# A change to a kernel

A Trainium2 kernel in raw Bass. Each change is traced through the code before it is run; then its result is given, and at the end why.

## The inputs

From the reference program:

~~~python
D_MODEL = 1024
BATCH = 1
SEQ = 512
DEPTH = 1
CHUNK = 64
POOL_GROUPS = 4
POOL_WINDOWS = (2, 4, 8, 16)
POOL_WIDTH = D_MODEL // 2
POOL_GROUP_DIM = POOL_WIDTH // POOL_GROUPS
SB_HEAD_DIM = 64
SB_HEADS = D_MODEL // 128
SB_WIDTH = SB_HEADS * SB_HEAD_DIM
SB_BLOCK = 128
MEM_LEN = 256
X_HEADS = 4
X_HEAD_DIM = D_MODEL // 16
X_WIDTH = X_HEADS * X_HEAD_DIM
N_BRANCHES = 3
D_FF = -(-8 * D_MODEL // (3 * 256)) * 256
RMS_EPS = 1e-6
IN_WIDTH = POOL_WIDTH + 3 * SB_WIDTH + X_WIDTH + N_BRANCHES * D_MODEL
DEPTH_2 = 2
N_MIXERS = 2
N_HGRN_LAYERS = (DEPTH_2 + 1) // 2
N_MLA_LAYERS = DEPTH_2 // 2
HGRN_EXPAND = 128
HGRN_HEADS = D_MODEL // HGRN_EXPAND
HGRN_VDIM = D_MODEL // HGRN_HEADS
HGRN_CHUNK = 64
MLA_HEADS = D_MODEL // 128
MLA_NOPE = 128
MLA_ROPE = 64
MLA_QK_HEAD = MLA_NOPE + MLA_ROPE
MLA_V_HEAD = 128
MLA_Q_LORA = D_MODEL // 4
MLA_KV_LORA = D_MODEL // 4
ROPE_THETA = 10000.0
Q_BLOCK = 128
D_FF_2 = 2816
FFN_CONV = 3
_drawn_inputs = setup_inputs
def setup_inputs(seed=0):
    out = dict(first_inputs(seed))
    for name, value in second_inputs(seed + 1).items():
        if name != "x":
            out[name + "_2"] = value
    return out
def setup_inputs(seed=0):
    import zlib
    import numpy as np
    out = dict(_drawn_inputs(seed))
    spreads = {}
    factors = {'pool_scale': 3.601,
     'norm_mem': 8.0,
     'norm_mix_post': 3.002,
     'norm_ffn_pre': 2.834,
     'norm_ffn_post': 4.221,
     'norm_mix_2': 5.392,
     'norm_ffn_2': 4.335,
     'hgrn_out_norm_2': 7.423,
     'mla_q_a_norm_2': 8.0,
     'mla_kv_a_norm_2': 8.0,
     'mla_q_norm_2': 8.0,
     'mla_k_norm_2': 8.0,
     'ffn_conv_b_2': 8.0}
    for name, (base, spread) in spreads.items():
        noise = np.random.default_rng([zlib.crc32(name.encode()), seed]).standard_normal(out[name].shape)
        drawn = base * np.exp(spread * noise) if base else spread * noise
        out[name] = __import__('jax').numpy.asarray(drawn.astype(out[name].dtype))
    for name, factor in factors.items():
        out[name] = (out[name] * factor).astype(out[name].dtype)
    return out
~~~

## The kernel

This version passes the check below. Parts that the changes do not touch are left out, as marked.

~~~python
from contextlib import ExitStack
import numpy as np
import concourse.bass as bass
from concourse import mybir
P = 128
S = 512
D = 1024
KD = D // P
M = 256
FF = 2816
NFF = FF // P
GROUPS = (12, NFF - 12)
# ... lines 13 to 15 left out
TILE = S
# ... lines 17 to 35 left out
_COLS = (
    ("g_mix_pre", 8), ("g_mem", 8), ("eps", 1), ("ones", 128), ("ident", 128), ("pool_scale", 4), ("g_mix_post", 8), ("g_ffn_pre", 8), ("g_ffn_post", 8),
# ... lines 38 to 52 left out
    def mark(self, *event):
        self.n += 1
        assert self.table.setdefault(event, self.n) == self.n, event
        return self.sem, 1
    def at(self, *event):
        return self.sem, self.table[event] if self.counted else 0
class NoInstruction:
    def then_inc(self, sem, by):
        return self
# ... lines 62 to 71 left out
    def wait_ge(self, sem, value):
        if self.real and self.met.get(id(sem), 0) < value:
            self.met[id(sem)] = value
            self.op.wait_ge(sem, value)
# ... lines 76 to 79 left out
class Memory:
    def __init__(self, nc, ctx):
# ... lines 82 to 93 left out
        self.ss = sb("sum_of_squares", TILE)
# ... lines 95 to 100 left out
        self.T = Signal(sem("s_tensor_done"))
        self.A = Signal(sem("s_scalar_done"))
        self.V = Signal(sem("s_vector_done"))
# ... lines 104 to 117 left out
    def col(self, name, k=0, n=1):
        c = COL[name] + k
        return self.par[:, c:c + n]
# ... lines 121 to 130 left out
    def sq_tile(self, k, width=TILE):
        return self.sq[:, k * TILE:k * TILE + width]
# ... lines 133 to 152 left out
def unit_of(m, *event):
    return m.U.table[event] - 1
def high_to(m, s, u):
    while s.unit <= min(u, m.n_units - 1):
        high(m, s)
# ... lines 158 to 162 left out
def products(m, t, out, base, pairs, start=True, stop=True):
    for n, (blk, xh, xl) in enumerate(pairs):
        c = base + blk * P
        t.op.matmul(out, m.wh[:, c:c + P], xh, start=start and n == 0, stop=False, skip_group_check=True)
        t.op.matmul(out, m.wl[:, c:c + P], xh, start=False, stop=False, skip_group_check=True)
        ins = t.op.matmul(out, m.wh[:, c:c + P], xl, start=False, stop=stop and n == len(pairs) - 1,
                          skip_group_check=True)
# ... lines 170 to 187 left out
def tokens(ap, half):
    return ap[:, half[0] * HALF:(half[0] + 1) * HALF] if half else ap
def pe_wide(m, t, kb, events, xh, xl, bank=None, half=()):
    bank = bank or m.gb
    sl = slice(kb * TILE, (kb + 1) * TILE)
    for b in range(WIDE):
        base = take_unit(m, t, b)
        ins = products(m, t, tokens(bank(b), half), base, [(kb, tokens(xh[:, sl], half), tokens(xl[:, sl], half))],
# ... lines 196 to 200 left out
def pe_sum_over_partitions(m, t, event, out, src):
    t.op.matmul(out, m.col("ones", 0, P), src, start=True, stop=True).then_inc(*m.T.mark(*event))
# ... lines 203 to 206 left out
def pe_split_sum(m, t, event, out, ones, parts):
    for n, x in enumerate(parts):
        ins = t.op.matmul(out, ones, x, start=n == 0, stop=n == 1, skip_group_check=True)
# ... lines 210 to 213 left out
def act_square(m, s, stage, j, src, width=TILE):
    if j == 0:
        s.op.activation(m.ss[:, 0:width], src, ACT.Square).then_inc(*m.A.mark(stage, "square", j))
        return
    if j > 2:
        s.wait_ge(*m.V.at(stage, "sum", j - 2))
    s.op.activation(m.sq_tile(j % 2, width), src, ACT.Square).then_inc(*m.A.mark(stage, "square", j))
# ... lines 221 to 227 left out
def dve_square_sum(m, v, stage, j, width=TILE):
    if j == 0:
        return
    v.wait_ge(*m.A.at(stage, "square", j))
    if j > 1:
        v.wait_ge(*m.V.at(stage, "sum", j - 1))
    v.op.tensor_tensor(m.ss[:, 0:width], m.ss[:, 0:width], m.sq_tile(j % 2, width), ALU.add)\
        .then_inc(*m.V.mark(stage, "sum", j))
# ... lines 236 to 243 left out
    for kb, half in pieces(stage):
# ... lines 245 to 247 left out
        pe_wide(m, t, kb, events, m.nh, m.nl, half=half)
# ... lines 249 to 254 left out
def square_place(m, j):
    return (m.ss[:, :], m.sq_tile(1), m.sq_tile(0))[j] if j < 3 else m.big_tile(j)
def pe_total_of_squares(m, t, stage):
    for j in range(VECTOR_SUMS + 1, KD):
        t.wait_ge(*m.A.at(stage, "square", j))
        t.op.matmul(m.ab(3), m.col("ones", 0, P), square_place(m, j), start=j == VECTOR_SUMS + 1, stop=False,
                    skip_group_check=True)
    t.wait_ge(*m.V.at(stage, "sum", VECTOR_SUMS))
    t.op.matmul(m.ab(3), m.col("ones", 0, P), m.ss[:, :], start=False, stop=True, skip_group_check=True)\
        .then_inc(*m.T.mark(stage, "total"))
def pe_norm_total(m, t, stage):
    t.wait_ge(*m.V.at(stage, "sum", KD - 1))
    pe_sum_over_partitions(m, t, (stage, "total"), m.ab(3), m.ss[:, :])
def act_norm_start(m, s, stage, first):
    first = unit_of(m, *first)
    high_to(m, s, first + WIDE + (3 if stage == "ffn0" else 1))
    s.tables(LOGEXP)
    s.wait_ge(*m.T.at(stage, "total"))
    act_rstd(m, s, (stage, "rstd"), m.rstd[:, :], m.ab(3), D)
    if not stage.startswith("ffn"):
        high_to(m, s, first + 2 * WIDE - (stage == "hgrn"))
# ... lines 276 to 281 left out
def pe_keep_busy(m, t, bank, widths):
    for w in widths:
        t.op.matmul(bank[:, 0:w], m.col("ones", 0, P), m.col("levels", 0, w), start=True, stop=True)
# ... lines 285 to 315 left out
def pe_memory_total(m, t):
    t.wait_ge(*m.V.at("mem", "sum", KD - 1))
    pe_sum_over_partitions(m, t, ("mem", "total"), m.ab(2, M), m.sq_tile(0, M))
# ... lines 319 to 327 left out
def act_start(m, s):
# ... lines 329 to 333 left out
    def squares(stage):
        for j in range(KD):
            (src, _, _), _ = start_tile(m, stage, j)
            if stage == "in" and j == KD // 2:
                s.wait_ge(*m.V.at("mem", "sum", KD - 1))
            s.op.activation(start_square(m, stage, j), src, ACT.Square).then_inc(*m.A.mark(stage, "square", j))
    s.tables(LOGEXP)
    s.wait_ge(m.s_raw[0], 16)
    for half in range(2):
# ... lines 343 to 351 left out
    high_to(m, s, 4)
    highs("in", (0, 1))
    high_to(m, s, 6)
# ... lines 355 to 358 left out
    s.wait_ge(*m.T.at("mem", "total"))
    act_rstd(m, s, ("mem", "rstd"), m.rstd2[:, 0:M], m.ab(2, M), D)
def dve_start(m, v):
# ... lines 362 to 370 left out
    def sums(stage, out):
        for j in range(1, KD):
            v.wait_ge(*m.A.at(stage, "square", j))
            if j > 1:
                v.wait_ge(*m.V.at(stage, "sum", j - 1))
            v.op.tensor_tensor(out, out if j > 1 else start_square(m, stage, 0), start_square(m, stage, j), ALU.add)\
                .then_inc(*m.V.mark(stage, "sum", j))
# ... lines 378 to 390 left out
    sums("mem", m.sq_tile(0, M))
    lows("in", range(4, KD))
    sums("in", m.ss[:, :])
# ... lines 394 to 407 left out
def pool_tiles(m, g):
    p, a, b = (m.sq_tile(0), m.sq_tile(1), m.ss[:, :]) if g % 2 else (m.big_tile(16), m.big_tile(17), m.rstd2)
# ... lines 410 to 413 left out
def pe_pool(m, t, g):
    bank = pool_bank(g)
    *_, src, _ = pool_tiles(m, g)
    t.wait_ge(*m.V.at("pool", "mixed", g))
# ... lines 418 to 432 left out
def dve_pool(m, v, g, between):
# ... lines 434 to 438 left out
    elif g:
        v.wait_ge(*m.T.at("in", "total"))
# ... lines 441 to 443 left out
    for k in range(g + 1):
        w = 1 << k
        v.op.tensor_copy(dst[:, 0:w], src[:, 0:w])
        v.op.tensor_tensor(dst[:, w:S], src[:, w:S], src[:, 0:S - w], ALU.add).then_inc(*m.V.mark("pool", "sum", g, k))
        if k == 0:
            between()
        v.wait_ge(*m.V.at("pool", "sum", g, k))
# ... lines 451 to 454 left out
    v.op.scalar_tensor_tensor(out=src, in0=src, scalar=1.0 / (2 << g), in1=p, op0=ALU.mult, op1=ALU.subtract)\
        .then_inc(*m.V.mark("pool", "mixed", g))
# ... lines 457 to 459 left out
def pe_cross(m, t):
# ... lines 461 to 469 left out
    def scores(tb):
        if tb:
            t.wait_ge(*m.A.at("cross", "exp", tb - 1))
        for h in range(4):
            r, tile = 64 * (h % 2), h // 2
            ins = t.op.matmul(m.ab(h % 2, M, (h // 2) * M), xq[r:r + 64, tile * TILE + tb * P:tile * TILE + (tb + 1) * P],
                              keys[r:r + 64, tile * M:(tile + 1) * M], start=h < 2, stop=h >= 2, skip_group_check=True)
# ... lines 477 to 498 left out
    for j in range(2):
        for h in (2 * j, 2 * j + 1):
            k, r = (h % 2) * 2 + h // 2, 64 * (h % 2)
            for mb in range(2):
                ins = t.op.matmul(m.a_bank[r:r + 64, j * 512:(j + 1) * 512],
                                  vals[:, j * M + mb * P + r:j * M + mb * P + r + 64],
                                  pt[:, (2 * k + mb) * TILE:(2 * k + mb + 1) * TILE], start=mb == 0, stop=mb == 1,
                                  skip_group_check=True)
# ... lines 507 to 524 left out
def act_cross(m, s):
# ... lines 526 to 534 left out
    for tb in range(TB):
# ... lines 536 to 542 left out
        if tb:
            probs(tb - 1)
            high_to(m, s, unit_of(m, "pool", tb) + SLOTS)
            act_pool(m, s, tb - 1)
    probs(TB - 1)
    high_to(m, s, unit_of(m, "stick", "q", 0) + SLOTS)
# ... lines 549 to 553 left out
    for u in range(2):
        if u:
            high_to(m, s, unit_of(m, "stick", "k", 0) + SLOTS)
# ... lines 557 to 648 left out
def pe_stick_scores(m, t, i, hh):
# ... lines 650 to 660 left out
    for kb in (0, 1, 3, 2):
        out, sl = zb[:, ZOFF[kb]:ZOFF[kb] + S - kb * P], slice(kb * P, (kb + 1) * P)
        t.op.matmul(out, keys[:, sl], queries[:, kb * P:S], start=kb != 3, stop=False, skip_group_check=True)
        t.op.matmul(out, keys[:, sl], m.ql[:, kb * P:S], start=False, stop=False, skip_group_check=True)
    for kb in range(TB):
        ins = t.op.matmul(zb[:, ZOFF[kb]:ZOFF[kb] + P], ident, mask, start=False, stop=False, skip_group_check=True)
    ins.then_inc(*m.T.mark("stick", "scores", i, hh))
def pe_stick_suffix(m, t, i, hh):
# ... lines 669 to 671 left out
    for x in stick_split(m):
        for kb in range(TB):
            for j in range(kb, TB):
                o = ZOFF[kb] + (j - kb) * P
                ins = t.op.matmul(zb[:, o:o + S - j * P], neg_tri if j == kb else neg_ones, x[:, ZOFF[j]:ZOFF[j] + S - j * P],
                                  start=False, stop=False, skip_group_check=True)
    ins.then_inc(*m.T.mark("stick", "suffix", i, hh))
def pe_stick_values(m, t, i):
# ... lines 680 to 682 left out
    for kb in range(TB):
        for hh in range(2):
            r, x = 64 * hh, lg[hh]
            ins = t.op.matmul(m.a_bank[r:r + 64, 3 * 512 + kb * P:4 * 512], vtok[:, kb * P + r:kb * P + r + 64],
                              x[:, ZOFF[kb]:ZOFF[kb] + S - kb * P], start=kb == 0, stop=kb == 3, skip_group_check=True)
# ... lines 688 to 691 left out
    for half in range(2):
# ... lines 693 to 753 left out
def act_stick(m, s, i):
    vtok = stick_tiles(m)[3]
    keep = [m.rstd2, m.ss[:, :]]
    first = unit_of(m, "stick", "v", i) - 2
# ... lines 758 to 761 left out
    def gate2(half):
        s.wait_ge(*m.V.at("stick", "gate2", i, half))
        s.op.activation(m.sq_tile(half), m.sq_tile(half), ACT.Sigmoid).then_inc(*m.A.mark("stick", "gate2", i, half))
    high_to(m, s, first + (4 if i else 3))
# ... lines 766 to 769 left out
    high_to(m, s, first + 5)
# ... lines 771 to 774 left out
    high_to(m, s, first + 6)
# ... lines 776 to 780 left out
    high_to(m, s, first + 7)
    gate2(0)
    high_to(m, s, first + 8)
    act_stick_weights(m, s, i, 0)
    high_to(m, s, first + 9)
# ... lines 786 to 789 left out
    high_to(m, s, first + 10)
# ... lines 791 to 796 left out
def dve_stick(m, v, i):
# ... lines 798 to 800 left out
    keep = [m.rstd2, m.ss[:, :]]
# ... lines 802 to 811 left out
    def gate2(half):
        v.wait_ge(*m.U.at("stick", "gate2", i, half))
        dve_scaled(m, v, m.sq_tile(half), m.gb(1)).then_inc(*m.V.mark("stick", "gate2", i, half))
        v.wait_ge(*m.A.at("stick", "gate2", i, half))
        v.wait_ge(*m.A.at("cross", "kept", 7))
        v.op.tensor_tensor(y(half), y(half), m.sq_tile(half), ALU.mult).then_inc(*m.V.mark("stick", "gated", i, half))
# ... lines 818 to 860 left out
def act_merge(m, s):
    for j in range(0, KD, 2):
        for n in range(2):
            high(m, s)
            s.tables(SIGMOID)
            s.wait_ge(*m.V.at("merge", "gate", j + n))
            s.op.activation(m.sq_tile(n), m.sq_tile(n), ACT.Sigmoid).then_inc(*m.A.mark("merge", "gate", j + n))
            if j == 0 and n == 0:
                act_stick_out(m, s, 3)
        high(m, s)
        for n in range(2):
            s.wait_ge(*m.V.at("merged", "all", j + n))
            s.op.activation(m.high_tile(j + n), m.big_tile(j + n), ACT.Copy).then_inc(*m.A.mark("merge", "high", j + n))
def dve_merge(m, v):
    for j in range(0, KD, 2):
        for n in range(2):
            v.wait_ge(*m.U.at("merge", "gate", j + n))
            if j:
                v.wait_ge(*m.V.at("merged", "all", j - 2 + n))
            dve_scaled(m, v, m.sq_tile(n), m.gb(n)).then_inc(*m.V.mark("merge", "gate", j + n))
            if j == 0 and n == 0:
                dve_stick_low_out(m, v, 3)
        for n in range(2):
            y = m.big_tile(j + n)
            v.wait_ge(*(m.U if n else m.T).at("merge", "out", j + n))
            v.wait_ge(*m.A.at("merge", "gate", j + n))
            v.op.tensor_tensor(m.sq_tile(n), m.sq_tile(n), m.gb(2 + n), ALU.mult)\
                .then_inc(*m.V.mark("merge", "gated", j + n))
            v.wait_ge(*m.V.at("merge", "gated", j + n))
            v.wait_ge(*m.V.at("merged", j + n))
            v.op.tensor_tensor(y, y, m.sq_tile(n), ALU.add).then_inc(*m.V.mark("merged", "all", j + n))
            v.wait_ge(*m.A.at("merge", "high", j + n))
            v.op.tensor_tensor(m.high_tile(j + n + 8), y, m.high_tile(j + n).bitcast(F32), ALU.subtract)\
                .then_inc(*m.V.mark("merge", "low", j + n))
def mixed_bank(m, j):
    return m.ab(j) if j < WIDE else m.gb(j % 4)
def pe_project_mix(m, t):
    hi, lo = m.bigr[:, 0:8 * TILE], m.bigr[:, 8 * TILE:16 * TILE]
    for kb in range(KD):
        t.wait_ge(*m.V.at("merge", "low", kb))
        pe_wide(m, t, kb, [("mixed", j) for j in range(WIDE)], hi, lo, m.ab)
    for j in range(WIDE, KD - 1):
        t.wait_ge(*(m.V.at("merge", "gate", 2 + j) if 3 < j < 6 else m.V.at("merge", "gated", 7 if j == 3 else 6)))
        pe_tile(m, t, ("mixed", j), mixed_bank(m, j), hi, lo)
    base = take_unit(m, t)
    for half in range(2):
        t.wait_ge(*m.A.at("mixed", "kept", 0 if half else 3))
        for kb in range(KD):
# ... lines 909 to 918 stand in the diff
    if stage == "mixed":
        return tokens(m.ab(2) if half else m.ab(3), (half,))
    return tokens(m.gb(2) if half else m.gb(0), (half,))
# ... lines 922 to 927 stand in the diff
    s.op.activation(tokens(m.sq_tile(1), (half,)), src, ACT.Square).then_inc(*m.A.mark(stage, "square", KD - 1, half))
def act_half_rstd(m, s, stage, half):
    s.tables(LOGEXP)
    s.wait_ge(*m.T.at(stage, "total", half))
    act_rstd(m, s, (stage, "rstd", half), tokens(m.rstd2, (half,)), half_total(m, stage, half), D)
def dve_half_sum(m, v, stage, half):
    out = tokens(m.ss[:, :], (half,))
    v.wait_ge(*m.A.at(stage, "square", KD - 1, half))
    v.wait_ge(*m.V.at(stage, "sum", KD - 2))
    v.op.tensor_tensor(out, out, tokens(m.sq_tile(1), (half,)), ALU.add).then_inc(*m.V.mark(stage, "sum", KD - 1, half))
def act_project_mix(m, s):
    first = unit_of(m, "mixed", 0)
    s.tables(LOGEXP)
    high_to(m, s, first + WIDE)
    for j in range(KD - 1):
        f = m.big_tile(j)
        high_to(m, s, first + SLOTS + j)
        if j == 0:
            s.wait_ge(*m.V.at("merge", "low", 7))
        s.wait_ge(*m.U.at("mixed", j))
        s.op.activation(f, mixed_bank(m, j), ACT.Copy).then_inc(*m.A.mark("mixed", "kept", j))
        s.wait_ge(*m.A.at("mixed", "kept", j))
        act_square(m, s, "mixed", j, f)
    s.wait_ge(*m.T.at("mixed", KD - 1, 0))
    act_half_square(m, s, "mixed", 0, last_mixed(m, 0))
    act_half_rstd(m, s, "mixed", 0)
    s.wait_ge(*m.U.at("mixed", KD - 1))
    act_half_square(m, s, "mixed", 1, last_mixed(m, 1))
# ... lines 956 to 964 stand in the diff
    late = fourth_unit(m, stage)
    for n, (j, half) in enumerate(pieces(stage)):
        src, hi, _ = residual_tile(m, j)
        s.wait_ge(*m.V.at(stage, "residual", j, *half))
        s.op.activation(tokens(hi, half), tokens(src, half), ACT.Identity, scale=m.col(gain, j))\
            .then_inc(*m.A.mark(*piece_event(stage, "high", j, half)))
        if n == 0 and stage == "ffn0":
            act_half_rstd(m, s, before, 1)
        if stage == "hgrn" and j >= GPSIMD_LOWS:
            s.op.activation(scaled_tile(m, j), src, ACT.Identity, scale=m.col(gain, j))\
                .then_inc(*m.A.mark(stage, "scaled", j))
        if stage == "hgrn" and half != (0,):
            s.op.activation(square_place(m, j), src, ACT.Square).then_inc(*m.A.mark(stage, "square", j))
        elif half != (0,) and j < 3:
            act_square(m, s, stage, j, src)
        if j == (4 if stage == "ffn0" else 2):
            high_to(m, s, late)
    if stage == "ffn0":
        for j in range(3, KD):
            act_square(m, s, stage, j, residual_tile(m, j)[0])
def dve_branch(m, v, before, stage, j, half, post_gain):
    h, f = tokens(residual_tile(m, j)[0], half), tokens(branch_tile(m, stage, j), half)
    for n in half or (0, 1):
        v.wait_ge(*m.A.at(before, "rstd", n))
    v.op.scalar_tensor_tensor(out=f, in0=f, scalar=m.col(post_gain, j), in1=tokens(m.rstd2, half), op0=ALU.mult,
                              op1=ALU.mult).then_inc(*m.V.mark(stage, "branch", j, *half))
    v.wait_ge(*m.V.at(stage, "branch", j, *half))
    v.op.tensor_tensor(h, h, f, ALU.add).then_inc(*m.V.mark(stage, "residual", j, *half))
def dve_last_branch(m, v, post_gain):
    j, h, f = KD - 1, residual_tile(m, KD - 1)[0], m.big_tile(KD - 1)
    for half in ((0,), (1,)):
        v.op.scalar_tensor_tensor(out=tokens(f, half), in0=last_mixed(m, *half), scalar=m.col(post_gain, j),
                                  in1=tokens(m.rstd2, half), op0=ALU.mult, op1=ALU.mult)\
            .then_inc(*m.V.mark("ffn0", "branch", j, *half))
    v.wait_ge(*m.V.at("ffn0", "branch", j, 1))
    v.op.tensor_tensor(h, h, f, ALU.add).then_inc(*m.V.mark("ffn0", "residual", j))
def dve_post_norm(m, v, before, stage, post_gain, gain):
    todo = pieces(stage)
    def low(j, half):
        if stage == "hgrn" and j >= GPSIMD_LOWS:
            return
        src, hi, lo = (tokens(x, half) for x in residual_tile(m, j))
        v.wait_ge(*m.A.at(*piece_event(stage, "high", j, half)))
        v.op.scalar_tensor_tensor(out=lo, in0=src, scalar=m.col(gain, j), in1=hi.bitcast(F32), op0=ALU.mult,
                                  op1=ALU.subtract).then_inc(*m.V.mark(*piece_event(stage, "low", j, half)))
    if stage == "ffn0":
        low(*todo[0])
    for n, (j, half) in enumerate(todo):
        if stage == "ffn0" and n == 0:
            continue
        if stage == "ffn0" and j == KD - 1:
            dve_last_branch(m, v, post_gain)
        else:
            dve_branch(m, v, before, stage, j, half, post_gain)
        if n > (stage == "ffn0"):
            low(*todo[n - 1])
    low(*todo[-1])
    if stage == "ffn0":
        dve_unit_low(m, v, fourth_unit(m, stage))
    if stage == "hgrn":
        for j in range(1, VECTOR_SUMS + 1):
            v.wait_ge(*m.A.at(stage, "square", j))
            if j > 1:
                v.wait_ge(*m.V.at(stage, "sum", j - 1))
            v.op.tensor_tensor(m.ss[:, :], m.ss[:, :], square_place(m, j), ALU.add).then_inc(*m.V.mark(stage, "sum", j))
    else:
        for j in range(1, KD):
            dve_square_sum(m, v, stage, j)
def fourth_unit(m, stage):
# ... lines 1034 to 1040 stand in the diff
    v.wait_ge(m.s_lo, u)
    v.op.tensor_tensor(m.wl[:, sl], m.raw[:, sl], m.wh[:, sl].bitcast(F32), ALU.subtract).then_inc(m.s_lo, 1)
def ffn_first(n, g, idx, half):
    return g == 0 and 2 * idx + half < WIDE
def ffn_bank(m, n, g, idx, half):
    return m.ab(half) if n == 0 and g == 0 and idx == 2 else m.gb(2 * (idx % 2) + half)
def ffn_operand(m, idx):
    return m.high_tile(idx), m.high_tile(idx + 12)
def ffn_y(m, n, idx, half):
    return m.ab(2 * (idx % 2) + half) if n else m.big_tile(8 + 2 * (idx % 2) + half)
def ffn_gate(m, idx):
    return m.big_tile(8 + 2 * (idx % 2))
def ffn_product(m, n, idx):
    return ffn_y(m, n, idx, 1) if n else ffn_gate(m, idx)
def pe_down_bank_free(m, t, n, g, b):
    stage, count = f"ffn{n}", GROUPS[g]
    if b < 4:
        t.wait_ge(*m.V.at(stage, "scaled", g, count - 2 + b // 2, b % 2))
    elif n:
        t.wait_ge(*m.V.at(stage, "low", g, count - 2 + (b - 4) // 2))
    elif g:
        t.wait_ge(*m.A.at(stage, "kept", 0, b))
    else:
        t.wait_ge(*m.A.at(stage, "rstd"))
def pe_ffn(m, t, n):
    stage = f"ffn{n}"
    pe_norm_start(m, t, stage, [(stage, "up", 0, k // 2, k % 2) for k in range(WIDE)])
    for g, count in enumerate(GROUPS):
        for idx in range(count):
            for half in range(2):
                b = 2 * (idx % 2) + half
                if ffn_first(n, g, idx, half):
                    continue
                if idx == 2 and n == 0 and g == 0:
                    t.wait_ge(*m.V.at(stage, "residual", KD - 1))
                elif idx > 1:
                    t.wait_ge(*m.V.at(stage, "scaled", g, 0 if idx == 4 and n == 0 and g == 0 else idx - 2, half))
                elif g and n == 0:
                    t.wait_ge(*m.A.at(stage, "kept", 0, b))
                elif g:
                    t.wait_ge(*m.V.at(stage, "residual", 0, b))
                out = ffn_bank(m, n, g, idx, half)
                if n == 0 and g == 0 and (idx, half) == (2, 0):
                    pe_tile(m, t, (stage, "up", g, idx, half), out, m.nh, m.nl, (0, 1, 2))
                    pe_norm_total(m, t, stage)
                    pe_tile(m, t, (stage, "up", g, idx, half), out, m.nh, m.nl, (3,))
                else:
                    pe_tile(m, t, (stage, "up", g, idx, half), out, m.nh, m.nl)
# ... lines 1089 to 1123 left out
def act_ffn(m, s, n):
# ... lines 1125 to 1129 left out
    for g, count in enumerate(GROUPS):
        s.tables(SILU)
        for idx in range(count):
            for half in range(2):
                y, c = ffn_y(m, n, idx, half), 22 * half + tile0 + idx
                s.wait_ge(*m.V.at(stage, "scaled", g, idx, half))
                if n:
# ... lines 1137 to 1140 left out
                    s.op.activation(y, m.sq_tile(half), ACT.Identity, bias=m.col(f"conv_b{n - 1}", c),
                                    scale=m.col(f"conv_w{n - 1}", 88 + c)).then_inc(*m.A.mark(stage, "tap2", g, idx, half))
                high_to(m, s, unit_of(m, stage, "up", g, idx, half) + SLOTS)
# ... lines 1144 to 1153 left out
        last = unit_of(m, stage, "out", g, KD - 1)
        if n == 1 and g == 0:
            high_to(m, s, last - 3)
            act_rope(m, s)
        high_to(m, s, last + (SLOTS - 1 if n else SLOTS - 2))
        for j in range(KD):
# ... lines 1160 to 1165 left out
            elif n == 0:
                for half in range(2):
                    s.wait_ge(*m.V.at(stage, "kept", g, j, half))
                    act_half_square(m, s, stage + "out", half, tokens(m.bank(j), (half,)))
                    if half == 0:
                        high_to(m, s, fourth_unit(m, "hgrn") - 1)
# ... lines 1172 to 1177 left out
        for half in range(2):
            act_half_rstd(m, s, "ffn0out", half)
def dve_ffn(m, v, n):
# ... lines 1181 to 1185 left out
    for g, count in enumerate(GROUPS):
        for idx in range(count):
# ... lines 1188 to 1190 left out
            for half in range(2):
                y, u, c = ffn_y(m, n, idx, half), m.sq_tile(half), 22 * half + tile0 + idx
# ... lines 1193 to 1231 left out
def dve_last_kept(m, v):
    f, ps = m.big_tile(KD - 1), m.bank(KD - 1)
    for half in range(2):
        out = tokens(ps, (half,))
        v.op.tensor_tensor(out, tokens(f, (half,)), out, ALU.add).then_inc(*m.V.mark("ffn0", "kept", 1, KD - 1, half))
        if half == 0:
            dve_square_sum(m, v, "ffn0out", KD - 2)
            dve_half_sum(m, v, "ffn0out", 0)
    dve_half_sum(m, v, "ffn0out", 1)
    dve_unit_low(m, v, fourth_unit(m, "hgrn") - 1)
def pe_post_ffn(m, t):
    t.wait_ge(*m.V.at("ffn0", "kept", 1, 1))
    pe_keep_busy(m, t, m.gb(1), (512, 256))
    pe_half_total(m, t, "ffn0out", 0)
    pe_keep_busy(m, t, m.gb(1), (128,))
    pe_half_total(m, t, "ffn0out", 1)
# ... lines 1248 to 1256 left out
def pe_fourth_tile(m, t, stage, tile, quarters):
# ... lines 1258 to 1261 left out
    if begun:
        ins.then_inc(*m.U.mark(stage, "projected", WIDE))
        t.unit += 1
def pe_project_out(m, t, stage, rest):
    for j in range(WIDE + 1, KD):
        t.wait_ge(*m.V.at(stage, "residual", j - 4))
        pe_tile(m, t, (stage, "projected", j), m.gb(j % 4), *rest)
    for j in (4, 5, 6):
        t.wait_ge(*m.V.at(stage, "residual", j))
def act_project_out(m, s, stage, gain):
    first = unit_of(m, stage, "projected", 0)
    for j in range(KD):
        high_to(m, s, first + max(j + 3, 4))
# ... lines 1275 to 1277 left out
def dve_project_out(m, v, stage, gain):
    for j in range(KD):
        dve_residual(m, v, stage, j, m.gb(j % 4), m.U.at(stage, "projected", j), gain)
# ... lines 1281 to 1297 left out
class Head:
    def __init__(self, m, i=0):
# ... lines 1300 to 1305 left out
        places = [t(17), m.sq_tile(0), m.sq_tile(1), m.col("w_mix", 0, S)]
# ... lines 1307 to 1326 left out
def pe_attend(m, t, i):
# ... lines 1328 to 1334 left out
    for c in range(TB):
        t.op.matmul(bank[:, c * P:(c + 1) * P], x.vtok[:, c * P:(c + 1) * P], x.diag[:, c * P:(c + 1) * P], start=c == 0,
                    stop=False, skip_group_check=True)
    for c, a, b in ((0, 0, 384), (1, 384, 640), (2, 640, 768)):
        ins = t.op.matmul(bank[:, (c + 1) * P:(c + 1) * P + b - a], x.vtok[:, c * P:(c + 1) * P], x.cross[:, a:b], start=False,
                          stop=c == 2, skip_group_check=True)
# ... lines 1341 to 1343 left out
def pe_finish(m, t, i):
    hi, lo, ones = head_squares(m)
    if i:
        t.wait_ge(*m.A.at("hgrn", "cross", i))
    if i == KD - 1:
        t.wait_ge(*m.A.at("hgrn", "head_square", i))
        pe_sum_over_partitions(m, t, ("hgrn", "total", i), m.ab(1), m.ss[:, :])
    else:
        t.wait_ge(*m.A.at("hgrn", "ones"))
        t.wait_ge(*m.V.at("hgrn", "square_low", i))
        pe_split_sum(m, t, ("hgrn", "total", i), m.ab(1), ones, (hi, lo))
def pe_pairs(m, t, left, right, event, bank, w):
    n = max(w, 32)
    for c in range(0, S, P):
        for o in range(0, P, n if w < 32 else 2 * n):
            rows = slice(c + o, c + o + n)
            cols = rows if w < 32 else slice(c + o + n, c + o + 2 * n)
            ins = t.op.matmul(m.ab(bank)[o:o + n, cols], left[:, rows], right[:, cols], start=c == 0, stop=c == S - P,
                              skip_group_check=True)
# ... lines 1363 to 1373 left out
def pe_across(m, t, i):
# ... lines 1375 to 1381 left out
    for kk, qq, out, first in ((kb[:, 0:P], qf[:, P:2 * P], 0, 1), (x.k0, qf[:, 2 * P:3 * P], 128, 0),
                               (x.k0, x.q3, 256, 0), (kb[:, P:2 * P], qf[:, 2 * P:3 * P], 384, 0),
                               (kb[:, P:2 * P], x.q3, 512, 1), (kb[:, 2 * P:3 * P], qf[:, 3 * P:4 * P], 640, 0)):
        ins = t.op.matmul(m.ab(1, P, out), kk, qq, start=bool(first), stop=False, skip_group_check=True)
# ... lines 1386 to 1455 left out
def pe_project_step(m, t, kb):
# ... lines 1457 to 1460 left out
    pe_wide(m, t, kb, [("ffn1", "projected", j) for j in range(WIDE)], m.bigr[:, 0:8 * TILE], m.bigr[:, 8 * TILE:16 * TILE])
# ... lines 1462 to 1474 left out
def act_attend(m, s, i):
    x = Head(m, i)
    s.wait_ge(*m.T.at("hgrn", "out", i))
    if i:
        s.wait_ge(*m.T.at("hgrn", "total", i - 1))
        s.wait_ge(*m.V.at("hgrn", "low_out", i - 1))
    s.op.activation(m.ss[:, :], out_bank(m, i), ACT.Square).then_inc(*m.A.mark("hgrn", "head_square", i))
    s.op.activation(x.o, out_bank(m, i), ACT.Copy).then_inc(*m.A.mark("hgrn", "o", i))
    if i < KD - 1:
        s.wait_ge(*m.A.at("hgrn", "head_square", i))
        s.op.activation(head_squares(m)[0], m.ss[:, :], ACT.Copy).then_inc(*m.A.mark("hgrn", "square_high", i))
def act_head_rstd(m, s, i):
    s.tables(LOGEXP)
    s.wait_ge(*m.T.at("hgrn", "total", i))
# ... lines 1489 to 1516 left out
def act_head(m, s, i):
    x = Head(m, i)
    last = i == KD - 1
    u = unit_of(m, "hgrn", "g", i) - (2 if 0 < i < KD - 1 else 0)
    if last:
        high_to(m, s, u + WIDE)
# ... lines 1523 to 1529 left out
    high_to(m, s, u + (2 if i else 3))
# ... lines 1531 to 1537 left out
    high_to(m, s, u + 3)
# ... lines 1539 to 1541 left out
    if not last:
        act_log(m, s, i + 1)
        high_to(m, s, u + 4)
# ... lines 1545 to 1554 left out
    high_to(m, s, u + 5 if not last else u + WIDE + 1)
# ... lines 1556 to 1558 left out
def act_recurrence(m, s):
    x = Head(m)
    act_norm_start(m, s, "hgrn", ("hgrn", "f", 0))
    s.op.activation(head_squares(m)[2], m.col("ones", 0, P), ACT.Copy).then_inc(*m.A.mark("hgrn", "ones"))
# ... lines 1563 to 1579 left out
    before = level_before(i, n, 4)
# ... lines 1581 to 1664 left out
def dve_head_square_low(m, v, i):
    hi, lo, _ = head_squares(m)
    v.wait_ge(*m.A.at("hgrn", "square_high", i))
    if i:
        v.wait_ge(*m.T.at("hgrn", "total", i - 1))
    v.op.tensor_tensor(lo, m.ss[:, :], hi.bitcast(F32), ALU.subtract).then_inc(*m.V.mark("hgrn", "square_low", i))
# ... lines 1671 to 1777 left out
class Latent:
    def __init__(self, m, h=0):
# ... lines 1780 to 1789 left out
        self.sqq, self.sqk, self.sqr = m.ss[:, :], m.sq_tile(0), self.krsq
        self.latent = [t(12 + k) for k in range(4)]
        self.squares = [t(5), t(6), t(3), t(4)]
        self.values = [m.rstd2, m.rstd[:, :], t(8), t(10), t(0), t(17), m.sq_tile(1), m.col("scan_keep", 0, S)]
# ... lines 1794 to 1799 left out
def pe_latent(m, t):
    x = Latent(m)
    def total(j, bank, src):
# ... lines 1803 to 1805 left out
    pe_tile(m, t, ("mla", "in", 3), m.gb(3), m.nh, m.nl, (0, 1))
    total(1, 1, x.squares[0])
    pe_tile(m, t, ("mla", "in", 3), m.gb(3), m.nh, m.nl, (2, 3))
    pe_tile(m, t, ("mla", "in", 4), m.ab(0), m.nh, m.nl, (0, 1))
    total(3, 2, x.squares[2])
    pe_tile(m, t, ("mla", "in", 4), m.ab(0), m.nh, m.nl, (2, 3))
# ... lines 1812 to 1816 left out
def act_latent(m, s):
    x = Latent(m)
    first = unit_of(m, "mla", "in", 0)
    high_to(m, s, first + WIDE + 1)
    s.tables(LOGEXP)
    def square(j):
# ... lines 1823 to 1827 left out
    square(0)
    square(1)
    square(2)
    s.wait_ge(*m.T.at("mla", "total"))
    act_rstd(m, s, ("mla", "rstd"), m.rstd[:, :], m.ab(3), D)
    high_to(m, s, first + WIDE + 2)
# ... lines 1834 to 1836 left out
    square(3)
    high_to(m, s, first + WIDE + 4)
# ... lines 1839 to 1841 left out
    high_to(m, s, first + WIDE + 5)
    s.wait_ge(*m.V.at("mla", "kr"))
    s.op.activation(x.krsq[R64, :], x.kr[R64, :], ACT.Square).then_inc(*m.A.mark("mla", "square_kr"))
    s.op.activation(x.ident, m.col("ident", 0, P), ACT.Copy)
    s.op.activation(x.mask, m.col("mla_mask", 0, P), ACT.Copy).then_inc(*m.A.mark("mla", "matrices"))
def dve_latent(m, v):
    x = Latent(m)
    def first_square(j):
        v.wait_ge(*m.A.at("mla", "square_in", j))
        v.wait_ge(*m.V.at("mla", "sum", KD - 1))
        v.op.scalar_tensor_tensor(out=x.squares[j], in0=m.ss[:, :], scalar=EPS * 256 / D, in1=x.squares[j], op0=ALU.mult,
                                  op1=ALU.add).then_inc(*m.V.mark("mla", "sum_in", j))
    def second_square(j):
        v.wait_ge(*m.A.at("mla", "square_in", j))
        v.wait_ge(*m.V.at("mla", "sum_in", j - 1))
        v.op.tensor_tensor(x.squares[j - 1], x.squares[j - 1], x.squares[j], ALU.add)\
            .then_inc(*m.V.mark("mla", "sum_in", j))
    def normed(j, factor, gain):
        v.wait_ge(*m.A.at("mla", "rstd_in", j | 1))
        v.op.scalar_tensor_tensor(out=x.latent[j], in0=m.gb(j), scalar=m.col(gain, j % 2), in1=factor, op0=ALU.mult,
                                  op1=ALU.mult).then_inc(*m.V.mark("mla", "normed_in", j))
    def low(j):
        v.wait_ge(*m.A.at("mla", "high_in", j))
        v.op.tensor_tensor(x.low(j), x.latent[j], x.high(j).bitcast(F32), ALU.subtract)\
            .then_inc(*m.V.mark("mla", "low_in", j))
    first_square(0)
    second_square(1)
    first_square(2)
    normed(0, x.factor_q, "g_qa")
    normed(1, x.factor_q, "g_qa")
    low(0)
    low(1)
    second_square(3)
    normed(2, x.factor_kv, "g_kva")
    normed(3, x.factor_kv, "g_kva")
    low(2)
    low(3)
    v.wait_ge(*m.U.at("mla", "in", 4))
    v.wait_ge(*m.A.at("mla", "rstd"))
    dve_scaled(m, v, x.kr, m.ab(0)).then_inc(*m.V.mark("mla", "kr"))
    v.wait_ge(*m.V.at("mla", "kr"))
    v.wait_ge(*m.V.at("rope"))
    v.op.scalar_tensor_tensor(out=x.stack, in0=x.kr, scalar=m.col("g_k", 1), in1=x.table, op0=ALU.mult, op1=ALU.mult)\
        .then_inc(*m.V.mark("mla", "stack"))
def pe_key_rope(m, t):
    x = Latent(m)
    t.wait_ge(*m.V.at("mla", "stack"))
    t.wait_ge(*m.V.at("mla", "normed_in", 3))
    t.op.matmul(m.gb(3), m.col("both", 0, P), x.stack, start=True, stop=True).then_inc(*m.T.mark("mla", "key_rope"))
def act_key_rope(m, s):
    x = Latent(m)
# ... lines 1893 to 1899 stand in the diff
    for name in front_order(h):
        base = take_unit(m, t)
        blk0 = 2 if name == "k" else 0
        if h and name == "q":
            t.wait_ge(*m.V.at("mla", "q_low", h - 1))
        if h:
            t.wait_ge(*{"q": m.A.at("mla", "rq", h - 1), "r": m.V.at("mla", "rotated", h - 1),
                        "k": m.V.at("mla", "normed", h - 1)}[name])
        else:
            t.wait_ge(*m.V.at("mla", "normed_in", FRONT_BANK[name]))
        t.wait_ge(*m.V.at("mla", "low_in", blk0 + 1))
        products(m, t, m.gb(FRONT_BANK[name]), base, [(kb, x.high(blk0 + kb), x.low(blk0 + kb)) for kb in range(2)])\
            .then_inc(*m.U.mark("mla", "front", name, h))
        t.unit += 1
def act_front(m, s, h):
    x = Latent(m, h)
    for name in front_order(h):
        s.wait_ge(*m.U.at("mla", "front", name, h))
        if name == "k":
            if h:
                s.wait_ge(*m.T.at("mla", "total_k", h - 1))
            s.op.activation(x.sqk, m.gb(2), ACT.Square).then_inc(*m.A.mark("mla", "square_k", h))
        elif name == "q":
            if h:
                s.wait_ge(*m.T.at("mla", "total_q", h - 1))
            s.op.activation(x.sqq, m.gb(0), ACT.Square).then_inc(*m.A.mark("mla", "square_q", h))
        else:
            if h:
                s.wait_ge(*m.V.at("mla", "sum_q", h - 1))
            s.op.activation(x.sqr[R128, :], m.gb(1)[R128, :], ACT.Square).then_inc(*m.A.mark("mla", "square_r", h))
    if h > 1:
        s.wait_ge(*m.T.at("mla", "scores", h - 2, 1))
    s.op.activation(x.q_parts[0], m.gb(0), ACT.Identity, scale=m.col("g_q", 0)).then_inc(*m.A.mark("mla", "q", h))
def dve_sum_k(m, v, h):
    x = Latent(m, h)
    v.wait_ge(*m.A.at("mla", "square_k", h))
    v.wait_ge(*m.A.at("mla", "square_kr"))
    v.op.tensor_tensor(x.sqk[R64, :], x.sqk[R64, :], x.krsq[R64, :], ALU.add).then_inc(*m.V.mark("mla", "sum_k", h))
def dve_sum_q(m, v, h):
    x = Latent(m, h)
    v.wait_ge(*m.A.at("mla", "square_r", h))
    v.wait_ge(*m.A.at("mla", "square_q", h))
    v.op.tensor_tensor(x.sqq[R128, :], x.sqq[R128, :], x.sqr[R128, :], ALU.add).then_inc(*m.V.mark("mla", "sum_q", h))
def dve_front(m, v, h):
    x = Latent(m, h)
    hi, lo = x.q_parts
    v.wait_ge(*m.A.at("mla", "q", h))
# ... lines 1947 to 1953 left out
    v.op.tensor_tensor(x.qrr[R64, :], x.qrr[R64, :], x.qrr[R128, :], ALU.add).then_inc(*m.V.mark("mla", "r_sum", h))
def pe_stats(m, t, h):
# ... lines 1956 to 1964 left out
    for tb in range(TB):
        for o in range(0, P, 32):
            ins = t.op.matmul(x.total_q[o:o + 32, tb:tb + 1], x.sqq[:, tb * P + o:tb * P + o + 32], m.col("ones"), start=tb == 0,
                              stop=tb == TB - 1, skip_group_check=True)
# ... lines 1969 to 1987 left out
    v.op.tensor_tensor(x.krn, x.krot, x.rk, ALU.mult).then_inc(*m.V.mark("mla", "k_rope", h))
def act_rotary_high(m, s, h):
    x = Latent(m, h)
    s.wait_ge(*m.V.at("mla", "r_sum", h))
# ... lines 1992 to 2011 left out
    v.op.tensor_tensor(lo, src, hi.bitcast(F32), ALU.subtract).then_inc(*m.V.mark("mla", "k_low", h, n))
def pe_values(m, t, half, blocks):
    x = Latent(m)
    base = take_unit(m, t)
    for tb in blocks:
# ... lines 2017 to 2026 left out
        for kb in range(2):
            c = base + kb * 4 * P
            hi, lo = (part(2 + kb)[:, tb * P:(tb + 1) * P] for part in (x.high, x.low))
            t.op.matmul(bank, hi, m.wh[:, c:c + 4 * P], start=kb == 0, stop=False, skip_group_check=True)
            t.op.matmul(bank, lo, m.wh[:, c:c + 4 * P], start=False, stop=False, skip_group_check=True)
            ins = t.op.matmul(bank, hi, m.wl[:, c:c + 4 * P], start=False, stop=kb == 1, skip_group_check=True)
# ... lines 2033 to 2041 left out
def pe_scores(m, t, h):
# ... lines 2043 to 2050 left out
    for qb in (3, 2, 0, 1):
# ... lines 2052 to 2058 left out
        t.op.matmul(out, q_hi[:, qb * P:n], k_hi[:, 0:n], start=qb != 0, stop=False, skip_group_check=True)
        t.op.matmul(out, q_hi[:, qb * P:n], k_lo[:, 0:n], start=False, stop=False, skip_group_check=True)
        t.op.matmul(out, q_lo[:, qb * P:n], k_hi[:, 0:n], start=False, stop=False, skip_group_check=True)
        for keys in x.kr_parts:
            t.op.matmul(out, x.r_stack[:, qb * P:n], keys[:, 0:n], start=False, stop=False, skip_group_check=True)
        ins = t.op.matmul(m.ab(0, P, SOFF[qb] + qb * P), x.ident, x.mask, start=False, stop=True, skip_group_check=True)
# ... lines 2065 to 2103 left out
def act_probs(m, s, h):
    x = Latent(m)
    s.wait_ge(*m.T.at("mla", "probs", h))
    if h:
        s.wait_ge(*m.T.at("mla", "out", h - 1))
    s.op.activation(x.pt[:, 0:512], m.ab(0, 512), ACT.Copy).then_inc(*m.A.mark("mla", "pt_first", h))
    s.op.activation(x.pt[:, 512:ZW], m.ab(0, ZW - 512, 512), ACT.Copy).then_inc(*m.A.mark("mla", "pt", h))
def pe_out(m, t, h):
# ... lines 2112 to 2116 left out
    for kb in range(TB):
        w = S - kb * P
        ins = t.op.matmul(m.ab(3, w, kb * P), x.values[4 * (h // 4) + kb][:, h % 4 * P:(h % 4 + 1) * P], x.pt[:, ZOFF[kb]:ZOFF[kb] + w],
                          start=kb == 0, stop=kb == 3, skip_group_check=True)
# ... lines 2121 to 2123 left out
    s.op.activation(m.high_tile(8 + h), m.ab(3), ACT.Copy).then_inc(*m.A.mark("mla", "kept", h))
# ... lines 2125 to 2128 left out
def pe_latent_step(m, t, kb):
# ... lines 2130 to 2134 left out
    pe_wide(m, t, kb, [("ffn2", "projected", j) for j in range(WIDE)], m.bigr[:, 8 * TILE:16 * TILE],
            m.bigr[:, 16 * TILE:24 * TILE])
def pe_heads(m, t):
# ... lines 2138 to 2148 left out
        if h:
            pe_out(m, t, h - 1)
        else:
            pe_values(m, t, 1, (3,))
        if h + 2 < KD:
            pe_front(m, t, h + 2)
        else:
            for kb in ((0, 1, 2), (4, 5))[h + 2 - KD]:
                pe_latent_step(m, t, kb)
        pe_probs(m, t, h)
        if h + 2 < KD:
            pe_stats(m, t, h + 2)
        else:
            pe_latent_step(m, t, (3, 6)[h + 2 - KD])
    pe_out(m, t, KD - 1)
    t.wait_ge(*m.A.at("mla", "rstd_k", KD - 1))
    pe_fourth_tile(m, t, "ffn2", 8, (0, 1))
    pe_latent_step(m, t, 7)
    pe_fourth_tile(m, t, "ffn2", 8, (2, 3))
    pe_project_out(m, t, "ffn2", (m.bigr[:, 8 * TILE:16 * TILE], m.bigr[:, 16 * TILE:24 * TILE]))
def act_heads(m, s):
    act_front(m, s, 0)
    act_key_rope(m, s)
    high_to(m, s, unit_of(m, "mla", "values", 0, TB - 1) + 3)
    act_values(m, s, 0, (0, 1))
    act_stats(m, s, 0)
    act_rotary_high(m, s, 0)
    act_values(m, s, 0, (2, 3))
    act_key_high(m, s, 0)
    high_to(m, s, unit_of(m, "mla", "values", 1, TB - 1))
    act_front(m, s, 1)
    high_to(m, s, unit_of(m, "mla", "values", 1, TB - 1) + 2)
    act_values(m, s, 1, (0, 1))
    act_stats(m, s, 1)
    act_rotary_high(m, s, 1)
    act_values(m, s, 1, (2,))
    projected = unit_of(m, "ffn2", "projected", 0)
    for h in range(KD):
        if h + 2 < KD:
            high_to(m, s, unit_of(m, "mla", "front", "r", h + 2))
        act_softmax(m, s, h)
        if h:
            act_keep(m, s, h - 1)
        else:
            act_values(m, s, 1, (3,))
        if h < KD - 1:
            act_key_high(m, s, h + 1)
        if h == KD - 1:
# ... lines 2197 to 2218 stand in the diff
    dve_key_low(m, v, 0, 1)
    dve_unit_low(m, v, unit_of(m, "mla", "values", 1, TB - 1))
    dve_sum_k(m, v, 1)
    dve_sum_q(m, v, 1)
    dve_front(m, v, 1)
    for h in range(KD):
# ... lines 2225 to 2230 stand in the diff
        if h < KD - 1:
            dve_rotary_low(m, v, h + 1)
        if h + 2 < KD:
            dve_sum_k(m, v, h + 2)
        if h < KD - 1:
            dve_key_low(m, v, h + 1, 0)
        if h + 2 < KD:
            dve_sum_q(m, v, h + 2)
        if h < KD - 1:
# ... lines 2240 to 2248 stand in the diff
    pe_memory(m, t)
    pe_norm_start(m, t, "in", [("cross", "q", 0), ("cross", "q", 1), ("pool", 0)])
    pe_memory_values(m, t)
    pe_cross(m, t)
    for i in range(4):
        pe_stick(m, t, i)
    pe_merge(m, t)
    pe_project_mix(m, t)
    pe_ffn(m, t, 0)
    pe_post_ffn(m, t)
    pe_recurrence(m, t)
    pe_ffn(m, t, 1)
    pe_latent(m, t)
    pe_heads(m, t)
    pe_ffn(m, t, 2)
def scalar_program(m, s):
    act_start(m, s)
    act_norm_start(m, s, "in", ("cross", "q", 0))
    act_memory_values(m, s)
    act_cross(m, s)
    for i in range(4):
        act_stick(m, s, i)
    act_merge(m, s)
    act_project_mix(m, s)
    act_post_norm(m, s, "mixed", "ffn0", "g_ffn_pre")
    act_ffn(m, s, 0)
    act_post_norm(m, s, "ffn0out", "hgrn", "g_mix2_0")
    act_recurrence(m, s)
    act_ffn(m, s, 1)
    act_latent(m, s)
    act_heads(m, s)
    act_ffn(m, s, 2)
def vector_program(m, v):
    dve_start(m, v)
    dve_memory_values(m, v)
    dve_cross(m, v)
    for i in range(4):
        dve_stick(m, v, i)
    dve_merge(m, v)
    dve_project_mix(m, v)
    dve_post_norm(m, v, "mixed", "ffn0", "g_mix_post", "g_ffn_pre")
    dve_ffn(m, v, 0)
    dve_post_norm(m, v, "ffn0out", "hgrn", "g_ffn_post", "g_mix2_0")
    dve_recurrence(m, v)
    dve_ffn(m, v, 1)
    dve_latent(m, v)
    dve_heads(m, v)
# ... lines 2296 to 2318 left out
def sync_program(m, q):
# ... lines 2320 to 2340 left out
    for j in range(KD):
        sl = slice(j * TILE, (j + 1) * TILE)
        q.wait_ge(*m.V.at("ffn2", "residual", 1, j))
# ... lines 2344 to 2385 left out
    mla = w["mla_w_in_2"][0]
    full += [tile(mla, j * P) for j in range(4)] + [rope(mla, 4 * P)]
    before = len(full)
# ... lines 2389 to 2402 left out
def parameters(w):
# ... lines 2404 to 2424 left out
    mat("ones", np.ones((P, P)))
    mat("neg_tri", -(r >= c).astype(np.float32))
    mat("neg_ones", -np.ones((P, P)))
# ... lines 2428 to 2444 left out
    mat("one", np.ones((P, 1)))
# ... lines 2446 to 2452 left out
        m.n_units, m.before = n_full + N_SHORT, before
# ... lines 2454 to 2485 left out
    full, short, before = weight_units(w)
# ... lines 2487 to 2499 left out
~~~

## The check

Each version is built for the chip and then run in the instruction-level simulator with its race detector on. The run must end, and the outputs must be finite and agree with the reference within bounds. A version can fail by a data race, a semaphore race, a deadlock, NaN or inf, wrong values, a read of memory that it has not written, or a refusal by the build. The simulator fills memory that was never written with NaN and refuses most reads of bytes that still belong to an earlier tile. The race detector takes semaphore waits and drains, with what follows from them, as order. Queue order serves between TensorE's matmuls and transposes, except in the row-tile case below; on another engine it does not order a compute instruction's write after an earlier compute instruction's read, whatever the distance. It also counts as data races, when nothing orders them, two engines on one PSUM bank and 32-partition quadrant, reads included; two matmuls from different row tiles of one tiling mode into one bank and quadrant; and two Pool instructions in which different Q7 cores both read or both write the same 16 partitions, the cores being counted from each operand's start partition. A wait on an engine's compute instruction covers its earlier compute instructions. Most reads of SBUF or PSUM bytes last written under another tensor's name are refused, padding included.

## Change 1, to the kernel above

~~~diff
--- before.py
+++ after.py
@@ -909,10 +909,10 @@
             pair = (kb, tokens(m.high_tile(kb), (half,)), tokens(m.high_tile(8 + kb), (half,)))
             ins = products(m, t, last_mixed(m, half), base, [pair], start=kb == 0, stop=kb == KD - 1)
             if half and kb == 4:
-                pe_half_total(m, t, "mixed", 0)
+                pe_mixed_total(m, t, 0)
         ins.then_inc(*(m.U.mark("mixed", KD - 1) if half else m.T.mark("mixed", KD - 1, 0)))
     t.unit += 1
-    pe_half_total(m, t, "mixed", 1)
+    pe_mixed_total(m, t, 1)
 def last_mixed(m, half):
     return tokens(m.ab(0) if half else m.gb(3), (half,))
 def half_total(m, stage, half):
@@ -922,6 +922,13 @@
 def pe_half_total(m, t, stage, half):
     t.wait_ge(*m.V.at(stage, "sum", KD - 1, half))
     pe_sum_over_partitions(m, t, (stage, "total", half), half_total(m, stage, half), tokens(m.ss[:, :], (half,)))
+def pe_mixed_total(m, t, half):
+    out, ones = half_total(m, "mixed", half), m.col("ones", 0, P)
+    t.wait_ge(*m.V.at("mixed", "sum", KD - 2))
+    t.op.matmul(out, ones, tokens(m.ss[:, :], (half,)), start=True, stop=False, skip_group_check=True)
+    t.wait_ge(*m.A.at("mixed", "square", KD - 1, half))
+    t.op.matmul(out, ones, tokens(m.sq_tile(1), (half,)), start=False, stop=True, skip_group_check=True)\
+        .then_inc(*m.T.mark("mixed", "total", half))
 def act_half_square(m, s, stage, half, src):
     if half == 0:
         s.wait_ge(*m.V.at(stage, "sum", KD - 3))
@@ -956,9 +963,7 @@
 def dve_project_mix(m, v):
     for j in range(KD - 1):
         dve_square_sum(m, v, "mixed", j)
-    dve_half_sum(m, v, "mixed", 0)
     dve_branch(m, v, "mixed", "ffn0", 0, (0,), "g_mix_post")
-    dve_half_sum(m, v, "mixed", 1)
 def branch_tile(m, stage, j):
     return m.bank(j) if stage == "hgrn" and j >= WIDE else m.big_tile(j)
 def act_post_norm(m, s, before, stage, gain):
@@ -1034,7 +1039,7 @@
     return unit_of(m, *(("ffn0", "up", 0, 0, 0) if stage == "ffn0" else ("hgrn", "f", 0))) + WIDE
 def units_by_vector(m):
     return (fourth_unit(m, "ffn0"), fourth_unit(m, "hgrn") - 1, unit_of(m, "mla", "values", 1, TB - 1),
-            unit_of(m, "ffn2", "projected", 1))
+            unit_of(m, "ffn2", "projected", 2))
 def dve_unit_low(m, v, u):
     sl = slice(u % SLOTS * UNIT, (u % SLOTS + 1) * UNIT)
     v.wait_ge(m.s_hi, u + 1)
@@ -1893,7 +1898,7 @@
     s.wait_ge(*m.T.at("mla", "key_rope"))
     s.op.activation(x.krot, m.gb(3), ACT.Copy).then_inc(*m.A.mark("mla", "key_rope"))
 def front_order(h):
-    return ("q", "r", "k") if h < 1 else ("k", "q", "r")
+    return ("q", "r", "k") if h < 1 else ("q", "k", "r")
 FRONT_BANK = {"q": 0, "r": 1, "k": 2}
 def pe_front(m, t, h):
     x = Latent(m)
@@ -2197,22 +2202,22 @@
             high_to(m, s, projected + 3)
         if h + 2 < KD:
             act_front(m, s, h + 2)
+        act_probs(m, s, h)
         if h == KD - 3:
             high_to(m, s, projected + 1)
-        act_probs(m, s, h)
-        if h == KD - 3:
-            high_to(m, s, projected + 2)
         if h + 2 < KD:
             act_stats(m, s, h + 2)
             act_rotary_high(m, s, h + 2)
+        if h == KD - 3:
+            high_to(m, s, projected + 2)
     act_keep(m, s, KD - 1)
     high_to(m, s, unit_of(m, "ffn2", "projected", 2) + 3)
     act_project_out(m, s, "ffn2", "g_ffn2_1")
 def dve_heads(m, v):
     dve_sum_q(m, v, 0)
+    dve_sum_k(m, v, 0)
     dve_front(m, v, 0)
     v.wait_ge(*m.V.at("mla", "r_sum", 0))
-    dve_sum_k(m, v, 0)
     dve_keys(m, v, 0)
     dve_rotary_low(m, v, 0)
     dve_key_low(m, v, 0, 0)
@@ -2225,6 +2230,8 @@
         dve_maxima(m, v, h)
         if h < KD - 1:
             dve_keys(m, v, h + 1)
+        if h == KD - 2:
+            dve_unit_low(m, v, unit_of(m, "ffn2", "projected", 2))
         dve_softmax(m, v, h)
         if h:
             dve_keep(m, v, h - 1)
@@ -2240,9 +2247,6 @@
             dve_key_low(m, v, h + 1, 1)
         if h + 2 < KD:
             dve_front(m, v, h + 2)
-        if h == KD - 3:
-            v.wait_ge(*m.V.at("mla", "r_sum", KD - 1))
-            dve_unit_low(m, v, unit_of(m, "ffn2", "projected", 1))
     dve_keep(m, v, KD - 1)
     dve_project_out(m, v, "ffn2", "g_ffn2_1")
 def tensor_program(m, t):
~~~

### Trace

Step 1. The hunks in order:
- `pe_project_mix` calls `pe_mixed_total` for both halves.
- `pe_mixed_total` sums `m.ss` and `m.sq_tile(1)` into ab(3) for half 0 and ab(2) for half 1. It waits on V and A and marks T.
- `dve_project_mix` loses both `dve_half_sum` calls, and with them the marks ("mixed","sum",7,half).
- `units_by_vector` and the Vector low move from unit projected+1 to projected+2, touching raw, wh, wl, s_hi and s_lo.
- `front_order` for h≥1 becomes q, k, r, over gb(0), gb(2), gb(1).
- `act_heads` moves `high_to(projected+1)` after `act_probs`, and `high_to(projected+2)` after `act_rotary_high`.
- `dve_heads` moves `dve_sum_k(0)` before `dve_front(0)`. The unit low goes to h=6, and the wait on `r_sum` 7 goes away.

Step 2. Is the mixed total arithmetically complete? `dve_square_sum` runs j=1..6, so after ("mixed","sum",6) `m.ss` holds squares 0..6. Square 7 goes to `tokens(m.sq_tile(1), (half,))`. The matmuls use start=True/stop=False, then start=False/stop=True, on the same 256 columns. The first clears the written bits and writes; the second adds. The result is squares 0..7 summed over partitions. Both moving operands are SBUF squares, and `pe_total_of_squares` accumulates the same kinds of operand.

Step 3. Could the tiles be unready or overwritten? `V.at("mixed","sum",KD-2)` covers `m.ss`, and `A.at("mixed","square",7,half)` covers the square. Half 0 of square 7 waits for V sum 5, the last Vector reader of `sq_tile(1)`. Half 1 writes columns 256..511 and TensorE's half-0 matmul reads 0..255, so they are disjoint. The next writer of `m.ss` is the ffn0 `act_square` with j=0, which has no wait of its own. In `act_post_norm` it needs `half != (0,)`, so it follows `act_half_rstd(m, s, before, 1)` at n==0. That call waits on T total 1, which covers all four matmuls. The same wait protects `sq_tile(1)` for ffn0 j=1. For `sq_tile(0)`, T total also follows V sum 6.

Step 4. Are the PSUM banks free? The branch `j == 3` in the loop from WIDE, and the wait on kept 3 before gb(3), imply WIDE=3. Mixed 0..2 are then in ab(0..2), 3 in gb(3), and 4..6 in gb(0..2). Half 0 total uses ab(3), which no mixed tile uses. Half 1 total uses ab(2), last read by ScalarE for kept 2; V sum 6 needs A square 6, which comes later on ScalarE than kept 2. The half-0 total interrupts the ab(0) accumulation after kb=4, but its start flag clears another bank only. ScalarE then reads gb(3) and ab(3), not ab(0). No collision is left here.

Step 5. Is there a cycle in this section? TensorE at kb=4 of half 1 waits for A square 7,0, which waits for T ("mixed",7,0), marked after half 0. After the half-1 loop it waits for A square 7,1, whose chain is T total 0, rstd 0, then U mixed 7, all issued earlier. Among the printed lines only `pe_half_total` waited on the removed V marks, and it now serves "ffn0out", whose sums remain. A waiter in left-out lines cannot be excluded.

Step 6. Does Vector lose an order? `dve_branch(..., 0, (0,))` waits A rstd 0, which follows kept 0 and its square, so big_tile(0) and rstd2 are ready. Later branches wait for rstd 1 before `dve_last_branch` reads ab(0) and gb(3). ScalarE's reads of both banks precede rstd 1. The first ffn0 sum into `m.ss` follows A square 1 of ffn0, hence T total 1 too.

Step 7. Front order, h=1, 4, 7. TensorE q waits V q_low h-1 and A rq h-1; k waits V normed h-1; r waits V rotated h-1. For gb(2), the earlier square_k reader must also be done, and V normed follows the statistics that consumed it. ScalarE q waits T total_q h-1 before writing `m.ss`, k waits T total_k h-1, and r waits V sum_q h-1. Each wait is keyed by name and so moves with its write. `dve_sum_q` waits both square_r and square_q, and `dve_sum_k` waits square_k, so no position is assumed. `dve_front` waits A q, still last on ScalarE; its read of gb(1) therefore does not meet square_r.

Step 8. Does q first deadlock? `pe_front(h+2)` q needs rq and q_low of h+1, produced in iteration h-1. Its k needs `dve_keys(h+1)`, in Vector iteration h and ahead of softmax(h). The ScalarE program still ends its request at "r", the last name. Whether the packed weights follow `front_order` is in the left-out unit builder; the printed lines do not decide it.

Step 9. `dve_sum_k(0)` earlier: it reads `sqk[R64]` and `krsq[R64]`, after A square_k 0 and square_kr. `sum_q` touches `sqq` and `sqr[R128]`, so the rows differ. The old `r_sum` wait stays before `dve_keys(0)`. `act_front(0)` issues square_k before q and needs nothing of the moved instruction.

Step 10. Unit projected+2. At h=5 ScalarE makes highs 0 and 1 after `act_probs(5)` and high 2 after `act_rotary_high(7)`. That needs V r_sum 7 from `dve_front(7)`, which is in Vector iteration 5. Vector waits `s_hi ≥ u+1` and `s_lo ≥ u` only in iteration 6, after `dve_keys(7)`, so the high is already issued in an iteration that needs nothing from it. TensorE iteration 5 uses no projected unit. In iteration 6 TensorE wants the low for `pe_latent_step(0)` before `pe_probs(6)`, and Vector gives it before `dve_softmax(6)`. The order matches, without a cycle.

Step 11. Is s_lo still ordered? Vector's increment waits for all u earlier ones. The other engine's list comes from `units_by_vector`, changed together with the call; its handover wait is left out. The unit low reads raw and wh and writes wl, none touched by neighbouring keys or softmax. The removed `r_sum` 7 wait guarded no read in the removed low, and `act_rotary_high` waits for r_sum itself.

Step 12. No printed line gives a fault. The riskiest new access is TensorE reading `sq_tile(1)` and `m.ss` directly while ScalarE heads for its ffn0 squares. It is closed by `s.wait_ge(*m.T.at(stage, "total", half))` in `act_half_rstd`. What remains is the unseen weight packing for the new front order and the unseen waits. The forecast is a pass.

Verdict before the run: it passes the check (chance of passing: 85 in 100).

### Result

The version passed the check. It also gave the right result on a Trainium2 chip.

## Why change 1 passed

A near version failed with a data race:

~~~text
RaceCondition: Serialization hazard (Vector (DVE) instruction with SBUF inputs in different quadrants then Vector (DVE) read through the second SBUF read interface): the earlier instruction is DVE instruction #1114 and engine DVE is only synchronized with DVE instructions through #1113 when the current instruction issues; the earlier instruction's two SBUF tensor inputs start in different quadrants (groups of 32 partitions), the current one has two SBUF tensor inputs or may run in a two-port perf mode (trn2: and reads a quadrant of the earlier one's second input), and the engine does not wait until it is empty before any instruction after the earlier one, the current one included: it can han [cut]
~~~

From that version to this one:

~~~diff
--- before.py
+++ after.py
@@ -2218,4 +2218,5 @@
     dve_sum_k(m, v, 0)
     dve_front(m, v, 0)
+    v.wait_ge(*m.V.at("mla", "r_sum", 0))
     dve_keys(m, v, 0)
     dve_rotary_low(m, v, 0)
~~~

The easiest place to break was the new neighbourhood of `dve_front(m, v, 0)`. It ends with `x.qrr[R64, :], x.qrr[R64, :], x.qrr[R128, :]` under `ALU.add`. The two SBUF inputs start in different quadrants, as the names suggest (their definitions are left out).

The Trainium skill's VectorE page, under "Two Vector instructions with no wait between them", states the rule. On trn2 such an instruction can hang with a later one that reads a shared quadrant through the second SBUF read interface. A wait on the first, an explicit DRAIN or a held instruction between them prevents this.

Moving `dve_sum_k(m, v, 0)` ahead puts `dve_keys(m, v, 0)` directly after the add. The kept line `v.wait_ge(*m.V.at("mla", "r_sum", 0))` waits on exactly that add. The kernel before the change had the same wait, followed by `dve_sum_k`.

The near version lacks only this line. Its message says that instruction #1114 has inputs in different quadrants and that DVE is synchronized only through #1113. So #1114 is likely the `r_sum` add, and the current instruction likely lies in `dve_keys`; the message names neither in source terms. The rule comes from both the message and the skill page. The near version was not run on a chip.

The trace in hindsight. The forecast was right. Step 9 came closest: it noted that the `r_sum` wait stays before `dve_keys(0)`, but never named the quadrant hazard.

Step 11 is false in "guarded no read in the removed low". `dve_front(7)` ends with the same kind of add, and the low reads two SBUF inputs, `m.raw` and `m.wh`; the wait kept that read off the add. The low has since moved behind iteration 6's maxima and keys; what separates the add from them is in left-out lines, and only the pass shows that the wait could go.

Steps 4 (WIDE), 8 (weight packing), 10 and 11 (`dve_keys`, `dve_softmax`, the handover wait) rested partly on left-out lines. The pass settles, for the simulator, the packing for the new front order, the unseen waiters and what follows `dve_front(7)`.

To carry over. When Vector instructions are reordered around one whose two SBUF inputs start in different quadrants, check that a wait on it, a DRAIN or a held instruction still comes no later than the next instruction that reads a shared quadrant through the second SBUF read interface, even where no data dependency asks for it.
